# Rescheduling of the feed-forward weight-sum DMAs on the GpSimd queue, with their semaphores

A Trainium2 kernel in raw Bass, reviewed for correctness before it was run.

## The reference

~~~python
import jax, jax.numpy as jnp
from jax import lax
import numpy as np
D_MODEL = 1024
BATCH = 1
SEQ = 512
DEPTH = 1
MIX_WIDTH = D_MODEL
N_BRANCH = 3
CONV_A_K = 3
CONF_K = 31
CHUNK = 128
SGU_HEADS = 8
SGU_HEAD_DIM = MIX_WIDTH // SGU_HEADS
D_FF = 4 * D_MODEL
EPS = 1e-6
IN_COLS = 3 * MIX_WIDTH + 2 * MIX_WIDTH + 2 * MIX_WIDTH + N_BRANCH * D_MODEL
SPLITS = tuple(int(s) for s in np.cumsum([MIX_WIDTH] * 7 + [D_MODEL] * 2))
kernel_name = "hybrid_conv_sgu_gated_block"
def rms_norm(x, g):
    xf = x.astype(jnp.float32)
    y = xf * lax.rsqrt(jnp.mean(xf * xf, axis=-1, keepdims=True) + EPS)
    return (y * g.astype(jnp.float32)).astype(x.dtype)
def layer_norm(x, g, b):
    xf = x.astype(jnp.float32)
    mu = jnp.mean(xf, axis=-1, keepdims=True)
    var = jnp.mean(jnp.square(xf - mu), axis=-1, keepdims=True)
    y = (xf - mu) * lax.rsqrt(var + EPS)
    return (y * g.astype(jnp.float32) + b.astype(jnp.float32)).astype(x.dtype)
def causal_dwconv(x, w):
    k, c = w.shape
    return lax.conv_general_dilated(
        x, w[:, None, :].astype(x.dtype), window_strides=(1,), padding=[(k - 1, 0)],
        dimension_numbers=("NWC", "WIO", "NWC"), feature_group_count=c)
def spatial_gating(u, v, ln_g, ln_b, ws, bs):
    b, s, w = v.shape
    v = layer_norm(v, ln_g, ln_b).reshape(b, s // CHUNK, CHUNK, SGU_HEADS, SGU_HEAD_DIM)
    causal = jnp.tril(jnp.ones((CHUNK, CHUNK), dtype=bool))
    ws_c = jnp.where(causal[None], ws, jnp.zeros_like(ws))
    mixed = jnp.einsum("hts,bcshd->bcthd", ws_c, v) + jnp.transpose(bs)[:, :, None]
    return u * mixed.reshape(b, s, w)
def hybrid_mixer(xn, w_in, conv_a_w, conf_dw_w, conf_dw_b, conf_ln_g, conf_ln_b,
                 sgu_ln_g, sgu_ln_b, sgu_ws, sgu_b, w_branch, w_out):
    z = xn @ w_in
    a_h, a_b, a_c, c_a, c_g, s_u, s_v, g_a, g_c, g_s = jnp.split(z, SPLITS, axis=-1)
    y_a = a_b * causal_dwconv(a_c * a_h, conv_a_w)
    y_c = causal_dwconv(c_a * jax.nn.sigmoid(c_g), conf_dw_w) + conf_dw_b
    y_c = jax.nn.silu(layer_norm(y_c, conf_ln_g, conf_ln_b))
    y_s = spatial_gating(jax.nn.gelu(s_u), jax.nn.gelu(s_v), sgu_ln_g, sgu_ln_b, sgu_ws, sgu_b)
    merged = (jax.nn.sigmoid(g_a) * (y_a @ w_branch[0])
              + jax.nn.sigmoid(g_c) * (y_c @ w_branch[1])
              + jax.nn.sigmoid(g_s) * (y_s @ w_branch[2]))
    return merged @ w_out
def setup_inputs(seed: int = 0) -> dict:
    key = jax.random.key(seed)
    ks = jax.random.split(key, 24)
    n = jax.random.normal
    f32 = jnp.float32
    def gain(k, shape):
        return 1.0 + 0.05 * n(k, shape, f32)
    return {
        "x": n(ks[0], (BATCH, SEQ, D_MODEL), f32),
        "norm_mix_pre": gain(ks[1], (DEPTH, D_MODEL)),
        "norm_mix_post": gain(ks[2], (DEPTH, D_MODEL)),
        "norm_ffn_pre": gain(ks[3], (DEPTH, D_MODEL)),
        "norm_ffn_post": gain(ks[4], (DEPTH, D_MODEL)),
        "w_in": n(ks[5], (DEPTH, D_MODEL, IN_COLS), f32) * D_MODEL ** -0.5,
        "conv_a_w": n(ks[6], (DEPTH, CONV_A_K, MIX_WIDTH), f32) * CONV_A_K ** -0.5,
        "conf_dw_w": n(ks[7], (DEPTH, CONF_K, MIX_WIDTH), f32) * CONF_K ** -0.5,
        "conf_dw_b": 0.02 * n(ks[8], (DEPTH, MIX_WIDTH), f32),
        "conf_ln_g": gain(ks[9], (DEPTH, MIX_WIDTH)),
        "conf_ln_b": 0.02 * n(ks[10], (DEPTH, MIX_WIDTH), f32),
        "sgu_ln_g": gain(ks[11], (DEPTH, MIX_WIDTH)),
        "sgu_ln_b": 0.02 * n(ks[12], (DEPTH, MIX_WIDTH), f32),
        "sgu_ws": n(ks[13], (DEPTH, SGU_HEADS, CHUNK, CHUNK), f32) * CHUNK ** -0.5,
        "sgu_b": 1.0 + 0.1 * n(ks[14], (DEPTH, SGU_HEADS, CHUNK), f32),
        "w_branch": n(ks[15], (DEPTH, N_BRANCH, MIX_WIDTH, D_MODEL), f32) * MIX_WIDTH ** -0.5,
        "w_out": n(ks[16], (DEPTH, D_MODEL, D_MODEL), f32) * D_MODEL ** -0.5,
        "w_ff1": n(ks[17], (DEPTH, D_MODEL, D_FF), f32) * D_MODEL ** -0.5,
        "w_ff2": n(ks[18], (DEPTH, D_FF, D_MODEL), f32) * D_FF ** -0.5,
    }
def reference(x, norm_mix_pre, norm_mix_post, norm_ffn_pre, norm_ffn_post, w_in, conv_a_w,
              conf_dw_w, conf_dw_b, conf_ln_g, conf_ln_b, sgu_ln_g, sgu_ln_b, sgu_ws, sgu_b,
              w_branch, w_out, w_ff1, w_ff2):
    for l in range(DEPTH):
        h = rms_norm(x, norm_mix_pre[l])
        m = hybrid_mixer(h, w_in[l], conv_a_w[l], conf_dw_w[l], conf_dw_b[l], conf_ln_g[l],
                         conf_ln_b[l], sgu_ln_g[l], sgu_ln_b[l], sgu_ws[l], sgu_b[l],
                         w_branch[l], w_out[l])
        x = x + rms_norm(m, norm_mix_post[l])
        h = rms_norm(x, norm_ffn_pre[l])
        f = jnp.square(jax.nn.relu(h @ w_ff1[l])) @ w_ff2[l]
        x = x + rms_norm(f, norm_ffn_post[l])
    return x
_drawn_inputs = setup_inputs
def setup_inputs(seed=0):
    import zlib
    import numpy as np
    out = dict(_drawn_inputs(seed))
    spreads = {}
    factors = {'conf_dw_b': 4.471,
     'conf_ln_g': 2.931,
     'conf_ln_b': 8.0,
     'sgu_ln_g': 4.687,
     'sgu_ln_b': 8.0}
    for name, (base, spread) in spreads.items():
        noise = np.random.default_rng([zlib.crc32(name.encode()), seed]).standard_normal(out[name].shape)
        drawn = base * np.exp(spread * noise) if base else spread * noise
        out[name] = __import__('jax').numpy.asarray(drawn.astype(out[name].dtype))
    for name, factor in factors.items():
        out[name] = (out[name] * factor).astype(out[name].dtype)
    return out
~~~

## The kernel before

This version passed the check below.

Parts that the change does not touch are left out, as marked.

~~~python
from contextlib import ExitStack
import concourse.bass as bass
from concourse import mybir
F32 = mybir.dt.float32
F32R = mybir.dt.float32r
ALU = mybir.AluOpType
ACT = mybir.ActivationFunctionType
P = 128
D = 1024
SEQ = 512
KT = D // P
CH = SEQ // P
HALF = D // 2
CONV_A = 3
CONF_K = 31
PAD = CONF_K - 1
QUARTERS = 4
EPS = 1e-6
ROOT_D = 32
assert ROOT_D ** 2 == D
RING = 4
RAW = 2
WARM = 10
X_LOADS = ((0,), (1,), (2, 3), (4, 5), (6, 7))
SUMSQ_BEFORE = {0: (0, 1), 1: (2, 3)}
NORMED_BEHIND = {3: (0, 1, 2, 3), 4: (4, 5, 6, 7)}
COL_A = 0
COL_CONF = COL_A + CONV_A
COL_CONF_B = COL_CONF + CONF_K
COL_LN_G = COL_CONF_B + 1
COL_LN_B = COL_LN_G + 1
COL_SGU_G = COL_LN_B + 1
COL_SGU_B = COL_SGU_G + 1
COLS = COL_SGU_B + 1
ROW_MIX_POST, ROW_FFN_PRE, ROW_FFN_POST = range(3)
U_V = 0
U_MIX = U_V + 2 * CH
PER_TILE = 6
U_GATE = U_MIX + PER_TILE * KT
U_OUT = U_GATE + 3 * 2 * KT
U_FF = U_OUT + KT
HALF_T = SEQ // 2
UP, DOWN = 0, 1
ORDER = ((1, 2, 5, 3, 6, 7, 4), (5, 1, 2, 3, 6, 7, 4))
PER_BLOCK = 2 * len(ORDER[UP])
PER_QUARTER = 2 * PER_BLOCK
UNITS = U_FF + QUARTERS * PER_QUARTER
BLOCK_UNITS = KT
SET_OF = {1: "11", 2: "12", 4: "22", 5: "22-21", 3: "21+12-11-22", 6: "21-22-11", 7: "11-21"}
X_DONE = {"11": 4, "12": 4, "22": 7, "22-21": 8, "21+12-11-22": 9, "21-22-11": 10, "11-21": 11}
H_ORDER = ("22", "22-21", "11", "12", "21+12-11-22", "21-22-11", "11-21")
H_SLOT = {"22": 4, "22-21": 0, "11-21": 0, "11": 1, "21-22-11": 1, "12": 2, "21+12-11-22": 3}
PLAIN = {1: (0, 0), 2: (1, 0), 3: (1, 1)}
SUMS = (5, 7, 6, 4)
FIRST_BLOCK = {5: (0, 0), 7: (1, 1), 6: (1, 1), 4: (1, 0)}
SECOND_BLOCK = {5: (0, 1), 7: (0, 1)}
SUM_ON_TOP = {6: 5, 4: 6}
MATRICES = 2 * QUARTERS
SLOTS = 10
SUM_BYTES = 8192
def ff_unit(q, f, product, h):
    return U_FF + q * PER_QUARTER + f * PER_BLOCK + 2 * ORDER[f].index(product) + h
def piece_of(u):
    q, n = divmod(u - U_FF, PER_QUARTER)
    f, n = divmod(n, PER_BLOCK)
    return q, f, ORDER[f][n // 2], n % 2
def ff_slot(u):
    return (u - U_FF) % SLOTS
def ff_loads(u):
    many = (u - U_FF) // SLOTS + 1
    return 16 * (U_FF // RAW + many if ff_slot(u) < RAW else many)
def block_at(f, block):
    k_half, n_half = block
    return 2 * (2 * k_half + n_half) if f == UP else CH * n_half + 2 * (1 - k_half)
def sum_at(product):
# ... lines 76 to 80 left out
ON_TOP_OF = {6: 1, 7: 6, 4: 7, 3: 5}
ADDS = {1: (1, 0, 1), 2: (1, 0, 1), 5: (0, 1, -1), 3: (1, 1, -1), 6: (1, 1, -1), 7: (0, 1, -1), 4: (0, 0, 1)}
FIRST_SUMS = tuple((0, product) for product in (5, 1, 3, 4))
def is_read(q, product):
    return product != 2 or q == QUARTERS - 1
def sums_after(q, product, t):
    earlier = sum(2 * is_read(p, n) for p in range(q) for n in ORDER[DOWN])
# ... lines 88 to 91 left out
SOURCE = {"22": "22", "11": "11", "12": "12", "22-21": "22", "11-21": "21", "21-22-11": "11",
          "21+12-11-22": "12"}
FINAL = (2, 3, 0, 1)
SQUARES = ((2, 0), (3, 0), (2, 1), (3, 1), (0, 1), (1, 1), (0, 0), (1, 0))
LAST_PRODUCT = {(1, 0): 2, (1, 1): 6, (0, 1): 7, (0, 0): 4}
TAPS_OWN = (4, 4, 3, 4)
TAPS_NEXT = (3, 3)
N_OWN, N_NEXT = sum(TAPS_OWN), sum(TAPS_NEXT)
N_LATE = CONF_K - 1 - N_OWN - N_NEXT
BLOCKS = ((0, 0), (1, 0), (2, 0), (0, 1), (1, 1), (2, 1), (3, 0), (3, 1))
BLOCK_PIECES = ([(n, piece) for n in range(2) for piece in range(CH - 1)] +
# ... lines 103 to 121 left out
def build(nc, x_d, xt_d, gain_d, units_d, cols_d, rows_d, ws_d, bs_d, out_d):
    kept_d = nc.dram_tensor("mixed_kept", (SEQ, D), F32, kind="Internal").ap()
    sums_d = nc.dram_tensor("weight_sums", (MATRICES * BLOCK_UNITS, P, D), F32, kind="Internal").ap()
    with ExitStack() as ctx:
        place = {}
        def sb(name, shape, dt=F32):
            place[name] = -(-nc.sbuf_base // 32) * 32
            return ctx.enter_context(nc.sbuf_tensor(name, shape, dt))
        def over(name, shape, first, skip=0, dt=F32):
            return nc.alloc_sbuf_tensor_at(name, shape, dt, offset=place[first] + 4 * skip)
        def sem(name):
            return ctx.enter_context(nc.semaphore(name))
# ... lines 134 to 173 left out
        sumsq = sb("sumsq", [P, 6 * CH])
        meansq = sb("meansq", [P, 4 * CH])
        rstd = sb("rstd", [P, 4 * CH])
        power = sb("power", [P, CH])
        gain = sb("gain", [P, KT])
        ps = ctx.enter_context(nc.psum_tensor("ps", [P, 8, 512], F32))
        raw_v = over("raw_v", [P, 2, D], "v_tile")
        raw_d = over("raw_d", [P, 2, D], "conf", 2 * D)
        slots = [raw[:, 0, :], raw[:, 1, :], raw_v[:, 0, :], raw_v[:, 1, :], weighted, row[2],
                 row[0], row[1], raw_d[:, 0, :], raw_d[:, 1, :]]
        def set_over(name, first, skip=0, many=4):
            return over(name, [P, many, CH, HALF_T], first, skip * D, dt=F32R)
        x_plain_hi, x_plain_lo = set_over("x_plain_hi", "b_hi"), set_over("x_plain_lo", "b_lo")
        x_diff_hi, x_diff_lo = set_over("x_diff_hi", "a_hi", 0, 3), set_over("x_diff_lo", "a_lo", 0, 3)
        h_hi, h_lo = set_over("h_hi", "c_hi"), set_over("h_lo", "c_lo")
        h22_hi, h22_lo = set_over("h22_hi", "a_hi", 3, 1), set_over("h22_lo", "a_lo", 3, 1)
        xs_hi, xs_lo = {}, {}
        for n, name in enumerate(("11", "12", "22", "11-21")):
            xs_hi[name], xs_lo[name] = x_plain_hi[:, n], x_plain_lo[:, n]
        for n, name in enumerate(("22-21", "21-22-11", "21+12-11-22")):
            xs_hi[name], xs_lo[name] = x_diff_hi[:, n], x_diff_lo[:, n]
        hs_hi, hs_lo = {}, {}
        for name, n in H_SLOT.items():
            hs_hi[name], hs_lo[name] = (h_hi[:, n], h_lo[:, n]) if n < 4 else (h22_hi[:, 0], h22_lo[:, 0])
        def plain(name, first, skip=0):
            return over(name, [P, CH, HALF_T], first, skip * D)
        x_of = {"11": plain("x11", "b_hi", 3), "12": plain("x12", "b_lo", 3), "21": plain("x21", "y_a"),
                "22-21": plain("x22_21", "conf"), "21-22-11": plain("x_s2", "c_hi", 0),
                "21+12-11-22": plain("x_s4", "c_hi", 1), "11-21": plain("x_s3", "c_hi", 2)}
        h_of = {"22": plain("h22", "duo"), "21": plain("h21", "y_a"), "11": plain("h11", "conf", 0),
                "12": plain("h12", "conf", 1)}
        back = over("back", [P, CH, D], "b_hi")
        end = over("end", [P, 4, D], "b_lo")
        end_row = end[:, 0, :]
        last_weighted = {2: end[:, 1, :], 3: end[:, 2, :], 0: end[:, 3, :], 1: over("end_a", [P, D], "a_hi")}
        raw_loaded = [sem(f"raw_loaded{n}") for n in range(SLOTS)]
        first_copied = [sem(f"first_copied{f}") for f in range(2)]
        two_summed = [sem(f"two_summed{f}") for f in range(2)]
        three_summed = [sem(f"three_summed{f}") for f in range(2)]
        four_summed = [sem(f"four_summed{f}") for f in range(2)]
        x_loaded = [sem(f"x_loaded{n}") for n in range(CH)]
        x_again = sem("x_again")
        gain_loaded = sem("gain_loaded")
        table_ready = sem("table_ready")
        xt_loaded = [sem(f"xt_loaded{n}") for n in range(len(X_LOADS))]
        half_loaded = sem("half_loaded")
        half_hi = sem("half_hi")
        half_lo = sem("half_lo")
        gained_hi = sem("gained_hi")
        gained_lo = sem("gained_lo")
        rstd_spread = sem("rstd_spread")
        row_rstd_ready = sem("row_rstd_ready")
        xn_ready = sem("xn_ready")
        rows_again = sem("rows_again")
        cols_loaded = sem("cols_loaded")
        spatial_loaded = [sem(f"spatial_loaded{n}") for n in range(2)]
        w_hi_ready = sem("w_hi_ready")
        w_lo_ready = sem("w_lo_ready")
        unit_done = sem("unit_done")
        consts_ready = sem("consts_ready")
        cols_scaled = sem("cols_scaled")
        sumsq_ready = sem("sumsq_ready")
        meansq_step = sem("meansq_step")
        rstd_ready = sem("rstd_ready")
        normed = sem("normed")
        turned = sem("turned")
        act_hi_ready = sem("act_hi_ready")
        act_lo_ready = sem("act_lo_ready")
        v_ready = sem("v_ready")
        bn_ready = sem("bn_ready")
        v_rstd_ready = sem("v_rstd_ready")
        v_normed = sem("v_normed")
        pads_ready = sem("pads_ready")
        th_ready = sem("th_ready")
        glu_ready = sem("glu_ready")
        tap0_ready = sem("tap0_ready")
        conf_tap = sem("conf_tap")
# ... lines 251 to 304 left out
        def block_whole(engine, c, half, before, first_unit):
            if c < CH - 1:
                engine.wait_ge(block_done, before + BLOCKS.index((c, half)) + 1)
            else:
                engine.wait_ge(unit_done, first_unit + CH * (half + 1))
        block = ctx.enter_context(nc.Block())
        @block.sync
        def _(sp):
            def load(unit, slot):
                sp.dma_start(raw[:, slot, :], units_d[unit]).then_inc(raw_loaded[slot], 16)
            def x_load(c):
                sp.dma_start(resid[:, c, :], x_d[c * P:(c + 1) * P, :]).then_inc(x_loaded[c], 16)
            def xt_load(n):
                ks = X_LOADS[n]
                sp.dma_start(xt[:, ks[0]:ks[-1] + 1, :], xt_d[ks[0]:ks[-1] + 1].rearrange("k p t -> p k t")
                             ).then_inc(xt_loaded[n], 16)
            sp.dma_start(raw[:, 0, 0:HALF], units_d[0, :, 0:HALF]).then_inc(half_loaded, 16)
            sp.dma_start(raw[:, 0, HALF:], units_d[0, :, HALF:]).then_inc(raw_loaded[0], 16)
            xt_load(2)
            load(1, 1)
            xt_load(3)
            for u in range(RAW, 3 * RAW):
                sp.wait_ge(w_lo_ready, u - RAW + 1)
                load(u, u % RAW)
                if u == RAW:
                    xt_load(4)
                elif u < 2 * RAW + 1:
                    for c in range(CH // 2):
                        x_load(CH // 2 * (u - RAW - 1) + c)
            sp.dma_start(cols[:, :, :], cols_d).then_inc(cols_loaded, 16)
            with sp.Fori(3, U_FF // RAW) as i:
                for slot in range(RAW):
                    sp.wait_ge(w_lo_ready, i * RAW + (slot - RAW + 1))
                    load(i * RAW + slot, slot)
            def ff_load(u):
                q, f, product, h = piece_of(u)
                slot = ff_slot(u)
                if u - U_FF >= SLOTS:
                    sp.wait_ge(w_lo_ready, u - SLOTS + 1)
                elif slot < 2:
                    sp.wait_ge(w_lo_ready, u - RAW + 1)
                elif slot < 4:
                    sp.wait_ge(spatial_done, KT)
                    sp.wait_ge(a_step, 3 * KT)
                    sp.wait_ge(s_step, 3 * KT)
                elif slot < 6:
                    sp.wait_ge(y_c_lo, KT)
                elif slot < 8:
                    sp.wait_ge(mixed_in, 4 * CH)
                else:
                    sp.wait_ge(mixed_kept[CH - 2 + h], 16)
                    sp.wait_ge(sumsq_ready, 4 * CH)
                if product in PLAIN:
                    src = units_d[U_FF + (2 * q + f) * BLOCK_UNITS + block_at(f, PLAIN[product]) + h]
                else:
                    src = sums_d[(2 * q + f) * BLOCK_UNITS + sum_at(product) + h]
                sp.dma_start(slots[slot], src).then_inc(raw_loaded[slot], 16)
            for n in range(4):
                ff_load(U_FF + n)
            for f in range(2):
                sp.wait_ge(two_summed[f], 32 * QUARTERS)
                sp.wait_ge(three_summed[f], 16 * QUARTERS)
                sp.wait_ge(four_summed[f], 16 * QUARTERS)
            for n in range(4, 6):
                ff_load(U_FF + n)
            for c in range(CH):
                if c == CH - 1:
                    for n in range(6, 8):
                        ff_load(U_FF + n)
                sp.wait_ge(mixed_in, 4 * c + 4)
                sp.dma_start(kept_d[c * P:(c + 1) * P, :], resid[:, c, :]).then_inc(mixed_kept[c], 16)
            for u in range(U_FF + 8, UNITS):
                ff_load(u)
            sp.wait_ge(unit_done, ff_unit(QUARTERS - 1, UP, 4, 1) + 1)
            for c in range(CH):
                sp.wait_ge(mixed_kept[c], 16)
            sp.dma_start(end_row, rows_d[ROW_FFN_POST:ROW_FFN_POST + 1, :].to_broadcast([P, D])
                         ).then_inc(end_row_loaded, 16)
            sp.dma_start(back[:, :, :], kept_d.rearrange("(c p) n -> p c n", p=P)).then_inc(back_loaded, 16)
            for n, c in enumerate(FINAL):
                for half in range(2):
                    sp.wait_ge(out_ready, 2 * n + half + 1)
                    w = slice(half * HALF, (half + 1) * HALF)
                    sp.dma_start(out_d[c * P:(c + 1) * P, w], by_token[:, c, w]).then_inc(out_stored, 16)
            sp.wait_ge(out_stored, 16 * 2 * CH)
        @block.gpsimd
        def _(pool):
            nc.gpsimd.memset(power[:, :], -0.5).then_inc(consts_ready, 1)
            nc.gpsimd.memset(ident[:, :], 0.0).then_inc(consts_ready, 1)
            nc.gpsimd.memset(mean_of[:, :], 1.0 / D).then_inc(consts_ready, 1)
            nc.gpsimd.memset(ones[:, :].bitcast(F32), 1.0).then_inc(consts_ready, 1)
            pool.wait_ge(consts_ready, 4)
            nc.gpsimd.affine_select(out=ident[:, :], in_=ident[:, :], compare_op=ALU.not_equal,
                                    fill=1.0, base=0, pattern=[[-1, P]],
                                    channel_multiplier=1).then_inc(consts_ready, 1)
            steps = 0
            def inverse_rms(n, column, second=None):
                nonlocal steps
                pool.wait_ge(sumsq_ready, max(column, second or 0) + 1)
                other = 0.0 if second is None else sumsq[:, second:second + 1]
                nc.gpsimd.tensor_scalar(meansq[:, n:n + 1], sumsq[:, column:column + 1], other, EPS,
                                        ALU.add, ALU.add).then_inc(meansq_step, 1)
                steps += 1
                pool.wait_ge(meansq_step, steps)
                nc.gpsimd.tensor_tensor(rstd[:, n:n + 1], meansq[:, n:n + 1], power[:, 0:1],
                                        ALU.pow).then_inc(rstd_ready, 1)
            for c in range(CH):
                inverse_rms(c, c)
            def load_spatial(j, slot):
                pool.dma_start(ws_raw[:, slot, :], ws_d[j]).then_inc(spatial_loaded[slot], 16)
                pool.dma_start(bs_row[:, slot, :],
                               bs_d[j:j + 1, :].to_broadcast([P, P])).then_inc(spatial_loaded[slot], 16)
            def mask_spatial(slot, loads):
                pool.wait_ge(spatial_loaded[slot], loads)
                nc.gpsimd.affine_select(out=ws_raw[:, slot, :], in_=ws_raw[:, slot, :],
                                        compare_op=ALU.is_ge, fill=0.0, base=0, pattern=[[1, P]],
                                        channel_multiplier=-1).then_inc(ws_masked, 1)
            for j in range(2):
                load_spatial(j, j)
            pool.wait_ge(bn_ready, 3 * CH)
            nc.gpsimd.tensor_scalar(v_rstd[:, 0, :], mv[:, :, 1], 1.0, EPS, ALU.mult,
                                    ALU.add).then_inc(v_rstd_ready, 1)
            pool.wait_ge(v_rstd_ready, 1)
            nc.gpsimd.tensor_tensor(v_rstd[:, 1, :], v_rstd[:, 0, :], power[:, :],
                                    ALU.pow).then_inc(v_rstd_ready, 1)
            def sum_of(m, product):
                at = m * BLOCK_UNITS + sum_at(product)
                return sums_d[at:at + 2].rearrange("h p n -> (h p) n")
            def two_blocks(m):
                q, f = divmod(m, 2)
                pool.wait_ge(first_copied[f], 16 * len(SUMS) * (q + 1))
                for product, block in SECOND_BLOCK.items():
                    at = U_FF + m * BLOCK_UNITS + block_at(f, block)
                    pool.dma_start(sum_of(m, product), units_d[at:at + 2].rearrange("h p n -> (h p) n"),
                                   accum_op=ALU.add, max_dma_last_dim=SUM_BYTES).then_inc(two_summed[f], 16)
            def three_blocks(m):
                q, f = divmod(m, 2)
                pool.wait_ge(two_summed[f], 32 * (q + 1))
                pool.dma_start(sum_of(m, 6), sum_of(m, 5), accum_op=ALU.add, max_dma_last_dim=SUM_BYTES).then_inc(three_summed[f], 16)
            def four_blocks(m):
                q, f = divmod(m, 2)
                pool.wait_ge(three_summed[f], 16 * (q + 1))
                pool.dma_start(sum_of(m, 4), sum_of(m, 6), accum_op=ALU.add, max_dma_last_dim=SUM_BYTES).then_inc(four_summed[f], 16)
            for j in range(KT):
                if j >= 2:
                    pool.wait_ge(s_step, 3 * (j - 1))
                    load_spatial(j, j % 2)
                mask_spatial(j % 2, 32 * (j // 2 + 1))
                if j >= 2:
                    four_blocks(j - 2)
                if j >= 1:
                    three_blocks(j - 1)
                two_blocks(j)
            four_blocks(MATRICES - 2)
            three_blocks(MATRICES - 1)
            four_blocks(MATRICES - 1)
            for j in range(KT):
                pool.wait_ge(conf_tap, KT * (N_OWN + N_NEXT) + N_LATE * (j + 1))
                if j == 0:
                    pool.wait_ge(s_step, 3 * KT)
                    nc.gpsimd.tensor_copy(u_act[:, :], conf[:, j, :]).then_inc(chan_sum, 1)
                else:
                    pool.wait_ge(chan_sum, j)
                    nc.gpsimd.tensor_tensor(u_act[:, :], u_act[:, :], conf[:, j, :],
                                            ALU.add).then_inc(chan_sum, 1)
            for j in range(1, KT):
                pool.wait_ge(squared, j + 1)
                if j > 1:
                    pool.wait_ge(sq_sum, j - 1)
                nc.gpsimd.tensor_tensor(nrm[:, 0, :], nrm[:, 0, :], nrm[:, j, :],
                                        ALU.add).then_inc(sq_sum, 1)
            for c in range(CH):
                inverse_rms(CH + 2 * c, CH + 3 * c, CH + 3 * c + 1)
                inverse_rms(CH + 2 * c + 1, CH + 3 * c + 2)
            for n, c in enumerate(FINAL):
                first = min(SQUARES.index((c, half)) for half in range(2))
                pool.wait_ge(sumsq_ready, 4 * CH + first + 1)
                nc.gpsimd.tensor_scalar(meansq[:, 3 * CH + n:3 * CH + n + 1],
                                        sumsq[:, 4 * CH + first:4 * CH + first + 1], EPS, 0.0,
                                        ALU.add, ALU.add).then_inc(meansq_step, 1)
        @block.scalar
        def _(act):
            def copy_hi(dst, src, scale=1.0):
                return nc.scalar.activation(dst, src, ACT.Copy, scale=scale)
            def split_hi(u, into=None, free=True):
                act.wait_ge(raw_loaded[u.raw], u.loads())
                if free and u.first >= RING:
                    act.wait_ge(unit_done, u.times(1, 1 - RING))
                copy_hi(w_hi[:, u.ring, :] if into is None else into,
                        raw[:, u.raw, :]).then_inc(w_hi_ready, 1)
            def ff_hi(u, into=None, free=True):
                slot = ff_slot(u)
                act.wait_ge(raw_loaded[slot], ff_loads(u))
                if free:
                    act.wait_ge(unit_done, u + 1 - RING)
                copy_hi(w_hi[:, u % RING, :] if into is None else into, slots[slot]).then_inc(w_hi_ready, 1)
            def after(u):
                act.wait_ge(unit_done, u.times(1, 1))
            def sum_squares(n, src, dump):
                nc.scalar.activation(dump, src, ACT.Square, scale=1 / ROOT_D,
                                     accum_out=sumsq[:, n:n + 1]).then_inc(sumsq_ready, 1)
            act.dma_start(xt[:, 0, :], xt_d[0]).then_inc(xt_loaded[0], 16)
            act.dma_start(gain[:, :], gain_d).then_inc(gain_loaded, 16)
            act.dma_start(xt[:, 1, :], xt_d[1]).then_inc(xt_loaded[1], 16)
            act.wait_ge(consts_ready, 1)
            nc.scalar.activation(sumsq[:, 0:CH], power[:, :], ACT.Copy).then_inc(table_ready, 1)
            def gain_hi(n):
                act.wait_ge(xt_loaded[n], 16)
                for k in X_LOADS[n]:
                    nc.scalar.activation(c_hi[:, k, :], xt[:, k, :], ACT.Copy,
# ... lines 515 to 552 left out
            def copy_first(j, f, product):
                source = j.times(BLOCK_UNITS, U_FF + block_at(f, FIRST_BLOCK[product]))
                into = j.times(BLOCK_UNITS, sum_at(product))
                act.dma_start(sums_d[bass.ds(into, 2)].rearrange("h p n -> (h p) n"),
                              units_d[bass.ds(source, 2)].rearrange("h p n -> (h p) n")
                              ).then_inc(first_copied[f], 16)
            def mix_tile(u, j, b):
# ... lines 560 to 668 left out
            def first_ff(units):
                for n in units:
                    act.wait_ge(unit_done, U_OUT + n + 1)
                    ff_hi(U_FF + n, free=False)
            def part(c):
                return slice(c % 2 * P, (c % 2 + 1) * P)
            def x_turned(c):
# ... lines 676 to 688 left out
                if c >= 2:
                    if c == 2:
                        act.wait_ge(block_done, len(BLOCKS) - 2)
                    if c == 3:
                        act.wait_ge(unit_done, U_FF)
                    act.wait_ge(x_diff, c - 1)
                    copy_hi(xs_hi["22-21"][:, :, part(c)], x_of["22-21"][:, :, part(c)]).then_inc(x_hi_ready, 1)
# ... lines 696 to 734 left out
            def set_hi(q, name):
                copy_hi(hs_hi[name], h_of[SOURCE[name]][:, :, :]).then_inc(set_hi_ready, 1)
            for q in range(QUARTERS):
                done(q, UP, 1, 0)
                if q:
# ... lines 740 to 803 left out
                for product in ORDER[DOWN]:
# ... lines 805 to 814 left out
                    for n, (c, half) in enumerate(SQUARES):
                        if q < QUARTERS - 1 or LAST_PRODUCT[c // 2, half] != product:
                            continue
                        act.wait_ge(mlp_sum, sums_after(q, product, c % 2))
# ... lines 819 to 822 left out
                        if (c, 1 - half) in SQUARES[:n]:
# ... lines 824 to 826 left out
                            nc.scalar.activation(rstd[:, last:last + 1], sumsq[:, 4 * CH + n:4 * CH + n + 1],
                                                 ACT.Sqrt, bias=meansq[:, last:last + 1]).then_inc(end_root, 1)
        @block.vector
        def _(dve):
            def lo(dst, src, hi, scale=None):
# ... lines 832 to 895 left out
            def conf_taps(tile, first, many, before):
                for n in range(many):
# ... lines 898 to 900 left out
                    nc.vector.scalar_tensor_tensor(
                        out=conf[:, tile, :], in0=glu[:, tile, k:k + SEQ],
                        scalar=cols[:, tile, COL_CONF + k:COL_CONF + k + 1], in1=conf[:, tile, :],
                        op0=ALU.mult, op1=ALU.add).then_inc(conf_tap, 1)
            def mix_tile(u, j, b, first):
                tile = j.times(1)
# ... lines 907 to 927 left out
                nc.vector.scalar_tensor_tensor(out=glu[:, tile, PAD:], in0=th, scalar=1.0,
                                               in1=ps[:, 1, :], op0=ALU.add,
                                               op1=ALU.mult).then_inc(glu_ready, 1)
                split_lo(u.plus(1 + RING))
# ... lines 932 to 943 left out
                for k in range(1, CONV_A):
                    if k > 1:
                        dve.wait_ge(a_step, j.times(3, k - 1))
                    nc.vector.scalar_tensor_tensor(
                        out=y_a[:, :], in0=prod[:, k:k + SEQ],
                        scalar=cols[:, tile, COL_A + k:COL_A + k + 1], in1=y_a[:, :],
                        op0=ALU.mult, op1=ALU.add).then_inc(a_step, 1)
                after(u.plus(4))
                dve.wait_ge(a_step, j.times(3, 2))
# ... lines 953 to 960 left out
                nc.vector.scalar_tensor_tensor(out=bias[:, :], in0=ps[:, 7, 0:P],
                                               scalar=cols[:, tile, COL_SGU_B:COL_SGU_B + 1],
                                               in1=bs_row[:, b, :], op0=ALU.mult,
                                               op1=ALU.add).then_inc(s_step, 1)
                dve.wait_ge(s_step, j.times(3, 1))
                by_chunk = "p (c t) -> p c t"
                nc.vector.scalar_tensor_tensor(out=y_s[:, :].rearrange(by_chunk, c=CH),
                                               in0=ps[:, 6, :].rearrange(by_chunk, c=CH),
                                               scalar=cols[:, tile, COL_SGU_G:COL_SGU_G + 1],
                                               in1=bias[:, :].unsqueeze(1).to_broadcast([P, CH, P]),
                                               op0=ALU.mult, op1=ALU.add).then_inc(s_step, 1)
                dve.wait_ge(u_ready, j.times(1, 1))
                dve.wait_ge(s_step, j.times(3, 2))
# ... lines 974 to 985 left out
            def add_branch(u, n, j, b, first=False):
# ... lines 987 to 991 left out
                nc.vector.scalar_tensor_tensor(out=into, in0=duo[:, b, :], scalar=1.0,
                                               in1=ps[:, 2 * b + 1, :], op0=ALU.add,
                                               op1=ALU.mult).then_inc(gated, 1)
                if not first:
                    dve.wait_ge(gated, n.times(1, 1))
                    nc.vector.tensor_tensor(merged[:, j.times(1), :], merged[:, j.times(1), :],
                                            y_a[:, :], ALU.add).then_inc(merged_ready, 1)
            with dve.Fori(0, KT // 2) as i:
                for b in range(2):
# ... lines 1001 to 1012 left out
            for j in range(KT):
# ... lines 1014 to 1021 left out
                if j == 5:
                    dve.wait_ge(stat_done, 2)
                    nc.vector.tensor_scalar(y_s[:, :], ps[:, 5, :], EPS, None, ALU.add).then_inc(var_step, 1)
                    dve.wait_ge(var_step, 1)
                    nc.vector.reciprocal(y_s[:, :], y_s[:, :]).then_inc(var_step, 1)
# ... lines 1027 to 1032 left out
                for t in SILU_TILES.get(j, ()):
                    dve.wait_ge(silu_th, t + 1)
                    nc.vector.scalar_tensor_tensor(out=nrm[:, t, :], in0=conf[:, t, :], scalar=1.0,
                                                   in1=nrm[:, t, :], op0=ALU.add,
                                                   op1=ALU.mult).then_inc(silu, 1)
                for t in SILU_TILES.get(j, ()):
# ... lines 1039 to 1053 left out
            def part(c):
                return slice(c % 2 * P, (c % 2 + 1) * P)
            def x_lo(name, done, at=slice(0, HALF_T)):
                dve.wait_ge(x_hi_ready, done)
                lo(xs_lo[name][:, :, at], x_of[name][:, :, at], xs_hi[name][:, :, at]).then_inc(x_lo_ready, 1)
            def x_turned(c):
                if c < 2:
# ... lines 1061 to 1074 left out
            for c in range(CH):
# ... lines 1076 to 1084 left out
                nc.vector.scalar_tensor_tensor(out=resid[:, c, :], in0=by_token[:, c, :],
                                               scalar=rstd[:, CH + 2 * c:CH + 2 * c + 1],
                                               in1=resid[:, c, :], op0=ALU.mult,
                                               op1=ALU.add).then_inc(mixed_in, 1)
                dve.wait_ge(mixed_in, 4 * c + 3)
                nc.vector.tensor_tensor(by_token[:, c, :], resid[:, c, :], row[1],
# ... lines 1091 to 1093 left out
                if c == CH - 1:
                    ff_lo(U_FF + 2)
                dve.wait_ge(rstd_ready, CH + 2 * c + 2)
                dve.wait_ge(mixed_in, 4 * c + 4)
# ... lines 1098 to 1100 left out
                for n in {CH - 2: (0, 1), CH - 1: (3,)}.get(c, ()):
                    ff_lo(U_FF + n)
            def minus(dst, first, second):
                return nc.vector.scalar_tensor_tensor(out=dst[:, :, :], in0=first[:, :, :], scalar=-1.0,
# ... lines 1105 to 1111 left out
            def join(q, product, name, h=None):
                bank = up_bank(q, product)
                if h is None:
                    at, src = h_of[name][:, :, :], ps[:, bank:bank + 2, :].rearrange("p b (e t) -> p (b e) t", e=2)
                else:
                    at = h_of[name][:, 2 * h:2 * h + 2, :]
                    src = ps[:, bank + h, :].rearrange("p (e t) -> p e t", e=2)
                nc.vector.tensor_tensor(at, src, at, ALU.add).then_inc(joined, 1)
            def set_lo(q, name):
                dve.wait_ge(set_hi_ready, len(H_ORDER) * q + H_ORDER.index(name) + 1)
# ... lines 1122 to 1127 left out
            def add_product(q, product, t):
# ... lines 1129 to 1135 left out
                else:
                    nc.vector.tensor_tensor(y, y, src, ALU.add if sign > 0 else ALU.subtract
                                            ).then_inc(mlp_sum, 1)
            def weigh(c, half):
                nc.vector.tensor_tensor(last_weighted[c][:, half_of(half)], by_token[:, c, half_of(half)],
                                        end_row[:, half_of(half)], ALU.mult).then_inc(out_weighted, 1)
            def finish(n, halves=(0, 1)):
# ... lines 1143 to 1148 left out
                for half in halves:
                    nc.vector.scalar_tensor_tensor(out=by_token[:, c, half_of(half)],
                                                   in0=last_weighted[c][:, half_of(half)],
                                                   scalar=scale,
                                                   in1=back[:, c, half_of(half)], op0=ALU.mult,
                                                   op1=ALU.add).then_inc(out_ready, 1)
            for q in range(QUARTERS):
                done(q, UP, 1, 0)
                split_behind(q, UP, 1, 0)
# ... lines 1158 to 1239 left out
                for n, product in enumerate(ORDER[DOWN]):
# ... lines 1241 to 1244 left out
                    if last_set:
                        set_lo(q, last_set)
                    if q == QUARTERS - 1 and product == 6:
                        for c in (2, 3):
                            weigh(c, 0)
                    if q == QUARTERS - 1 and product == 7:
                        dve.wait_ge(out_weighted, 4)
                        finish(0)
                    if q == QUARTERS - 1 and product == 4:
                        dve.wait_ge(mlp_sum, sums_after(q, product, 0))
                        weigh(0, 0)
# ... lines 1256 to 1261 left out
                    for h in range(2):
                        if q == QUARTERS - 1 and product == 6:
                            dve.wait_ge(mlp_sum, sums_after(q, product, 1))
                            weigh(2 + h, 1)
                        split_behind(q, DOWN, product, h)
                    if product == 5:
                        for t in range(2):
                            add_product(q, product, t)
                    if q < QUARTERS - 1:
                        continue
                    if product == 2:
# ... lines 1273 to 1282 left out
            finish(3)
        @block.tensor
        def _(pe):
            def products(bank, left_hi, left_lo, right_hi, right_lo, first, final, on_top=False):
# ... lines 1287 to 1318 left out
            def turn(n, c, banks):
                pe.wait_ge(normed, n + 1)
                for g in range(2):
                    for k in range(4):
                        at = (4 * g + k) * P
                        mm = nc.tensor.transpose(ps[:, banks + g, k * P:(k + 1) * P],
                                                 by_token[:, c, at:at + P], ident[:, :])
                    mm.then_inc(turned, 1)
            def resident_products(first_unit, hi, low, second_hi, second_lo, before_piece, between):
# ... lines 1328 to 1446 left out
            def down_tile(q, product, t):
                hi, low = hs_hi[SET_OF[product]], hs_lo[SET_OF[product]]
                again = on(product) or (product == 2 and q > 0)
                at = slice(t * P, (t + 1) * P)
                for k in range(CH):
                    u = ff_unit(q, DOWN, product, k // 2)
                    w = slice(k % 2 * HALF, (k % 2 + 1) * HALF)
                    mm = products(down_bank(q, product) + t, hi[:, k, at], low[:, k, at],
                                  w_hi[:, u % RING, w], w_lo[:, u % RING, w], k == 0 and not again,
                                  k == CH - 1, again)
# ... lines 1457 to 1468 left out
            def down_bank_free(q, product, t):
# ... lines 1470 to 1473 left out
                elif on(product):
                    pe.wait_ge(mlp_sum, sums_after(q, ON_TOP_OF[product], t))
            for q in range(QUARTERS):
                for product in ORDER[UP]:
                    for h in range(2):
# ... lines 1479 to 1491 left out
SILU_TILES = {5: (0,), 6: (1, 2, 3), 7: (4, 5, 6, 7)}
def resident(buffer, n):
    return buffer[:, 2 * n:2 * n + 2, :].rearrange("p k t -> p (k t)")
def kernel(x, norm_mix_pre, norm_mix_post, norm_ffn_pre, norm_ffn_post, w_in, conv_a_w, conf_dw_w,
# ... lines 1496 to 1509 left out
    units = [token_units(s_v), interleave(c_g, c_a, a_h, a_c, a_b, s_u), interleave(g_a, w_branch[0]),
             interleave(g_s, w_branch[2]), interleave(g_c, w_branch[1]), token_units(w_out)]
    for q in range(QUARTERS):
        up = w_ff1[:, q * D:(q + 1) * D].reshape(2, CH, P, 2, 2, 2, P)
        units += [up.transpose(0, 3, 4, 2, 5, 1, 6).reshape(-1, P, D), token_units(w_ff2[q * D:(q + 1) * D])]
# ... lines 1515 to 1526 left out
    }
    arrays = {name: np.ascontiguousarray(a) for name, a in arrays.items()}
    nc = bacc.Bacc("TRN2", target_bir_lowering=False, num_devices=1)
    ins = [nc.dram_tensor(name, a.shape, F32, kind="ExternalInput").ap() for name, a in arrays.items()]
    out = nc.dram_tensor("y_out", (SEQ, D), F32, kind="ExternalOutput").ap()
# ... lines 1532 to 1535 left out
~~~

## The change

The block sums of the feed-forward weights are built in DRAM by accumulating DMAs issued from GpSimd. The change spreads them over more of the mixer: the sums for product 5 stay beside the spatial tiles, those for products 7 and 6 move beside the channel sums of the conformer branch, and those for product 4 follow the squares. Product 7 gets its own semaphore, `side_summed`, so the chain 5, 6, 4 no longer waits for a sum it does not use. The values and the order of additions into each sum stay the same.

~~~diff
--- before.py
+++ after.py
@@ -208,8 +208,9 @@
         last_weighted = {2: end[:, 1, :], 3: end[:, 2, :], 0: end[:, 3, :], 1: over("end_a", [P, D], "a_hi")}
         raw_loaded = [sem(f"raw_loaded{n}") for n in range(SLOTS)]
         first_copied = [sem(f"first_copied{f}") for f in range(2)]
         two_summed = [sem(f"two_summed{f}") for f in range(2)]
+        side_summed = [sem(f"side_summed{f}") for f in range(2)]
         three_summed = [sem(f"three_summed{f}") for f in range(2)]
         four_summed = [sem(f"four_summed{f}") for f in range(2)]
         x_loaded = [sem(f"x_loaded{n}") for n in range(CH)]
         x_again = sem("x_again")
@@ -361,9 +362,10 @@
                 sp.dma_start(slots[slot], src).then_inc(raw_loaded[slot], 16)
             for n in range(4):
                 ff_load(U_FF + n)
             for f in range(2):
-                sp.wait_ge(two_summed[f], 32 * QUARTERS)
+                sp.wait_ge(two_summed[f], 16 * QUARTERS)
+                sp.wait_ge(side_summed[f], 16 * QUARTERS)
                 sp.wait_ge(three_summed[f], 16 * QUARTERS)
                 sp.wait_ge(four_summed[f], 16 * QUARTERS)
             for n in range(4, 6):
                 ff_load(U_FF + n)
@@ -429,37 +431,35 @@
                                     ALU.pow).then_inc(v_rstd_ready, 1)
             def sum_of(m, product):
                 at = m * BLOCK_UNITS + sum_at(product)
                 return sums_d[at:at + 2].rearrange("h p n -> (h p) n")
-            def two_blocks(m):
+            def two_blocks(m, product, summed):
                 q, f = divmod(m, 2)
                 pool.wait_ge(first_copied[f], 16 * len(SUMS) * (q + 1))
-                for product, block in SECOND_BLOCK.items():
-                    at = U_FF + m * BLOCK_UNITS + block_at(f, block)
-                    pool.dma_start(sum_of(m, product), units_d[at:at + 2].rearrange("h p n -> (h p) n"),
-                                   accum_op=ALU.add, max_dma_last_dim=SUM_BYTES).then_inc(two_summed[f], 16)
+                at = U_FF + m * BLOCK_UNITS + block_at(f, SECOND_BLOCK[product])
+                pool.dma_start(sum_of(m, product), units_d[at:at + 2].rearrange("h p n -> (h p) n"),
+                               accum_op=ALU.add, max_dma_last_dim=SUM_BYTES).then_inc(summed[f], 16)
             def three_blocks(m):
                 q, f = divmod(m, 2)
-                pool.wait_ge(two_summed[f], 32 * (q + 1))
-                pool.dma_start(sum_of(m, 6), sum_of(m, 5), accum_op=ALU.add, max_dma_last_dim=SUM_BYTES).then_inc(three_summed[f], 16)
+                pool.wait_ge(two_summed[f], 16 * (q + 1))
+                pool.dma_start(sum_of(m, 6), sum_of(m, 5), accum_op=ALU.add,
+                               max_dma_last_dim=SUM_BYTES).then_inc(three_summed[f], 16)
             def four_blocks(m):
                 q, f = divmod(m, 2)
                 pool.wait_ge(three_summed[f], 16 * (q + 1))
-                pool.dma_start(sum_of(m, 4), sum_of(m, 6), accum_op=ALU.add, max_dma_last_dim=SUM_BYTES).then_inc(four_summed[f], 16)
+                pool.dma_start(sum_of(m, 4), sum_of(m, 6), accum_op=ALU.add,
+                               max_dma_last_dim=SUM_BYTES).then_inc(four_summed[f], 16)
             for j in range(KT):
                 if j >= 2:
                     pool.wait_ge(s_step, 3 * (j - 1))
                     load_spatial(j, j % 2)
                 mask_spatial(j % 2, 32 * (j // 2 + 1))
-                if j >= 2:
-                    four_blocks(j - 2)
-                if j >= 1:
-                    three_blocks(j - 1)
-                two_blocks(j)
-            four_blocks(MATRICES - 2)
-            three_blocks(MATRICES - 1)
-            four_blocks(MATRICES - 1)
+                if j:
+                    two_blocks(j - 1, 5, two_summed)
+            two_blocks(MATRICES - 1, 5, two_summed)
             for j in range(KT):
+                two_blocks(j, 7, side_summed)
+                three_blocks(j)
                 pool.wait_ge(conf_tap, KT * (N_OWN + N_NEXT) + N_LATE * (j + 1))
                 if j == 0:
                     pool.wait_ge(s_step, 3 * KT)
                     nc.gpsimd.tensor_copy(u_act[:, :], conf[:, j, :]).then_inc(chan_sum, 1)
@@ -472,8 +472,10 @@
                 if j > 1:
                     pool.wait_ge(sq_sum, j - 1)
                 nc.gpsimd.tensor_tensor(nrm[:, 0, :], nrm[:, 0, :], nrm[:, j, :],
                                         ALU.add).then_inc(sq_sum, 1)
+            for m in range(MATRICES):
+                four_blocks(m)
             for c in range(CH):
                 inverse_rms(CH + 2 * c, CH + 3 * c, CH + 3 * c + 1)
                 inverse_rms(CH + 2 * c + 1, CH + 3 * c + 2)
             for n, c in enumerate(FINAL):
~~~

## The check

The check is the build for the chip, then a run in the instruction-level simulator with its race detector on. The run must end, and the outputs must be finite and agree with the reference within bounds. The ways it can end:

A. it passes
B. a data race: two accesses to the same memory (SBUF, PSUM or DRAM) that nothing orders, a PSUM bank conflict among them
C. a semaphore race: a wait that different increments can meet, or an increment or clear that is not ordered with a wait and can change what the wait sees
D. deadlock or hang: instructions wait on each other for ever, whether the build finds the cycle, the simulator stops, or the run times out
E. NaN or inf turns up in an output or on the way
F. wrong values: finite, but they differ from the reference by more than the check allows
G. a read of memory that was never written or still holds another tile's data, or an access out of bounds
H. the build refuses the kernel: no space, an operand or instruction that the hardware rules do not allow, or a check of the builder such as low-precision accumulation
I. the chip stops the program with an error

## The review, before the run

**Completion counts of the chained sums (least trusted).** `two_summed[f]` now gets 16 from each product 5 DMA, for m = f, f+2, f+4, f+6. All eight of these DMAs are issued before the first `three_blocks`: seven by `two_blocks(j - 1, 5, two_summed)` in the spatial loop, the eighth just behind it. Between m = 0 and m = 2 the pool waits only on `first_copied`, `s_step` and `spatial_loaded`. No wait there shows that the m = 0 accumulate has landed through its own semaphore `two_summed`.

`three_blocks(0)` then does `pool.wait_ge(two_summed[f], 16 * (q + 1))`, which is a wait for 16. Four DMAs worth 64 in total have been issued on that semaphore by then. If none of them is known to have landed by then, any of them, or a mixture of their partial increments, can satisfy it. The same holds for m = 2 (32 of 64) and m = 4 (48 of 64). In that case only the wait for 64 names a definite set.

The Trainium skill's page "DMA: Bandwidth & Descriptors" says two DMAs in flight must not share a semaphore this way. It adds that sharing one queue does not order their completions. The DMA behind the wait reads `sum_of(m, 5)`, exactly the bytes whose arrival would then be in doubt.

The old schedule avoided this. In trip j it issued `four_blocks(j - 2)`, `three_blocks(j - 1)`, `two_blocks(j)`. The wait for m's sums came in trip m+1, and the next DMA on the same parity came in trip m+2. Each wait therefore asked for everything issued so far (32, 64, …). Two semaphores by parity sufficed because of that.

**`three_summed` repeats the pattern.** All eight `three_blocks` are issued in the channel-sum loop. The first `four_blocks` comes after the squares loop and waits for 16 of 64. The `conf_tap`, `chan_sum` and `squared` waits in between make early completion likely but order nothing.

**`first_copied`.** The wait for m moved from trip m to trip m+1, behind `mask_spatial` of tile m+1. The masking of tile m+1 therefore no longer holds ScalarE's copies for m+2 behind that wait; at best the masking of tile m+2 does. Whether `copy_first` in tile m+2 runs before its use of the mask is in lines not shown. This is a second possible semaphore race of the same kind.

**SP totals.** Each parity receives 4 × 16 on `two_summed`, `side_summed`, `three_summed` and `four_summed`. SP waits for `16 * QUARTERS` = 64 on each. These are full totals, so later reads of `sums_d` are safe if the sums are right. `side_summed` has no intermediate wait, so it is sound.

**Loads before those waits.** `ff_load(U_FF + n)` for n in 0..3 covers products 1 and 2, both in `PLAIN`. They read `units_d`, not the sums.

**Deadlock.** SP now waits until after the squares loop. The pool's path there needs `conf_tap`, `s_step` and `squared`, which belong to the mixer, and every mixer unit is loaded before `U_FF`. `inverse_rms` comes after `four_blocks`, which needs nothing from SP. No cycle found.

**Values and addresses.** `SECOND_BLOCK` is indexed for 5 and 7, both present. Product 6 adds sum 5 and product 4 adds sum 6, as before. If completions fall in issue order the numbers are unchanged.

**Memory and build.** The moved DMAs go DRAM to DRAM, so no SBUF or PSUM tile changes owner. Shapes, dtype and `max_dma_last_dim` are unchanged, and two more semaphores are a small addition. More accumulating DMAs can be outstanding, but each destination is distinct within a stage.

A simulated run may well deliver the DMAs in order with right values. The race detector is the obstacle, because these waits do not identify their increments. The alternatives are that it reports the unordered read of the sum as a data race, or that it treats one queue's completions as ordered and passes.

A 0.20, B 0.11, C 0.61, D 0.03, E 0.01, F 0.02, G 0.01, H 0.01, I 0.00

Forecast: C

## The result

The version failed with a semaphore race.

~~~text
SemaphoreRace: Pool (I-551) waits for semaphore $116 three_summed0 >= 16, which can be met by Pool (I-477) (incremented it to 16) and also by Pool (I-519) (incremented it to 64): on hardware the wait may pass after either.
~~~

## The repair

A later version passed the same check. Against the failing version:

~~~diff
--- before.py
+++ after.py
@@ -428,30 +428,31 @@
                                     ALU.add).then_inc(v_rstd_ready, 1)
             pool.wait_ge(v_rstd_ready, 1)
             nc.gpsimd.tensor_tensor(v_rstd[:, 1, :], v_rstd[:, 0, :], power[:, :],
                                     ALU.pow).then_inc(v_rstd_ready, 1)
             def sum_of(m, product):
                 at = m * BLOCK_UNITS + sum_at(product)
                 return sums_d[at:at + 2].rearrange("h p n -> (h p) n")
             def two_blocks(m, product, summed):
                 q, f = divmod(m, 2)
-                pool.wait_ge(first_copied[f], 16 * len(SUMS) * (q + 1))
+                copies = len(SUMS) * (q + 1 if product == 5 else QUARTERS)
+                pool.wait_ge(first_copied[f], 16 * copies)
                 at = U_FF + m * BLOCK_UNITS + block_at(f, SECOND_BLOCK[product])
                 pool.dma_start(sum_of(m, product), units_d[at:at + 2].rearrange("h p n -> (h p) n"),
                                accum_op=ALU.add, max_dma_last_dim=SUM_BYTES).then_inc(summed[f], 16)
             def three_blocks(m):
-                q, f = divmod(m, 2)
-                pool.wait_ge(two_summed[f], 16 * (q + 1))
+                f = m % 2
+                pool.wait_ge(two_summed[f], 16 * QUARTERS)
                 pool.dma_start(sum_of(m, 6), sum_of(m, 5), accum_op=ALU.add,
                                max_dma_last_dim=SUM_BYTES).then_inc(three_summed[f], 16)
             def four_blocks(m):
-                q, f = divmod(m, 2)
-                pool.wait_ge(three_summed[f], 16 * (q + 1))
+                f = m % 2
+                pool.wait_ge(three_summed[f], 16 * QUARTERS)
                 pool.dma_start(sum_of(m, 4), sum_of(m, 6), accum_op=ALU.add,
                                max_dma_last_dim=SUM_BYTES).then_inc(four_summed[f], 16)
             for j in range(KT):
                 if j >= 2:
                     pool.wait_ge(s_step, 3 * (j - 1))
                     load_spatial(j, j % 2)
                 mask_spatial(j % 2, 32 * (j // 2 + 1))
                 if j:
                     two_blocks(j - 1, 5, two_summed)
~~~

## Which parts matter

Each of these was run through the same check:

- only the part of the repair at lines 437 to 437 (from `pool.wait_ge(first_copied[f], 16 * len(SUMS) * (q + 1))`) of the failing version: failed with a semaphore race, as before
- only the part of the repair at lines 442 to 443 (from `q, f = divmod(m, 2)`) of the failing version: failed with a semaphore race, as before
- only the part of the repair at lines 447 to 448 (from `q, f = divmod(m, 2)`) of the failing version: passed the check

## Why

**The fault.** The change moved all eight `three_blocks(j)` calls into the channel-sum loop and all eight `four_blocks(m)` calls behind the squares loop. The wait in `four_blocks` kept its old per-matrix count:

`pool.wait_ge(three_summed[f], 16 * (q + 1))`

With `q, f = divmod(m, 2)`, `three_summed[0]` receives 16 from the DMAs for m = 0, 2, 4 and 6, which is 64 in all. In program order all four are issued before Pool's first wait on that semaphore. That wait, in `four_blocks(0)`, has q = 0 and so asks for 16.

**The message.** It matches this arithmetic. "incremented it to 16" is the first DMA on the semaphore (m = 0), and "incremented it to 64" is the fourth (m = 6). The instruction numbers agree: I-519 minus I-477 is 42. From trip 1 on, a trip of the channel-sum loop makes seven Pool calls: two in `two_blocks`, two in `three_blocks`, then `conf_tap`, `chan_sum` and the add. Trip 0 also makes seven, with `s_step` and the copy as its last two. Six trips make 42.

Between the DMA for m = 0 and the wait, Pool waits on `first_copied`, `two_summed`, `conf_tap`, `s_step`, `chan_sum`, `squared` and `sq_sum`. None of these is raised by a `three_blocks` DMA or by another DMA issued after one on the Pool queue; `chan_sum` and `sq_sum` come from Pool's own adds and copy, whose completion says nothing of a DMA. So the wait for 16 does not identify which DMA met it.

In the old schedule each `four_blocks` wait was for the newest increment of its parity. Trip j ran `four_blocks(j - 2)` before `three_blocks(j - 1)`, and the next increment on the same semaphore came in trip j + 1.

**What repairs it.** The part at lines 447 to 448, `pool.wait_ge(three_summed[f], 16 * QUARTERS)`, passes the check alone. It asks for 64, which only all four DMAs together can supply. That cures this wait, because after it every `three_blocks` DMA of that parity has landed. It cannot stall, since all eight `three_blocks` DMAs are issued earlier on the same engine.

**What the check does not need.** The part at line 437 and the part at lines 442 to 443 each fail alone, and neither is needed for the pass.

Line 437 changes nothing in effect. Product 5 for m = 6 and m = 7 has already waited for 256 on each `first_copied`, before any product 7 DMA is issued.

Lines 442 to 443 are different. `two_summed[0]` also has four DMAs issued before `three_blocks(0)` waits for 16, yet the checker accepts this. One reading fits. After the product 5 DMA for m = 0 (trip 1), trip 2 issues `load_spatial(2, 0)` on the same queue, and `mask_spatial` waits for it. The same holds for every product 5 DMA up to m = 5. The only ones without a later awaited load are m = 6 and m = 7, whose own waits ask for the full 64. If the checker takes one queue's completions in order, the smaller counts are already known to be met.

After the last `load_spatial` no such observed DMA exists, so `three_summed` gets no cover. That the checker works this way is an inference; the runs do not settle it.

## On a chip

Yes in principle. The Trainium skill's page "DMA: Bandwidth & Descriptors" says that engine increments from later DMAs can fill the count before an earlier DMA has landed, so `four_blocks(0)` could read an incomplete product 6 sum and give finite wrong weights. The same page asks for one semaphore per in-flight slot, which `three_summed` does not give; whether the `two_summed` waits could miss on a chip is not settled here. No chip run is shown, and the long work between issue and wait makes an actual miss on `three_summed` unlikely.

## The review in hindsight

The letter was right. The deciding step was counting what is outstanding at the wait: "All eight `three_blocks` are issued in the channel-sum loop. The first `four_blocks` comes after the squares loop and waits for 16 of 64." It also judged correctly that the waits in between "order nothing".

The ranking was off. The review put `two_summed` first as least trusted and treated `three_summed` as a repetition. The run of the `four_blocks` part alone passed, so the checker does not object to the `two_summed` waits. The step "No wait there shows that the m = 0 accumulate has landed" lists `spatial_loaded` but does not ask whether a later load on the same queue might count as evidence in the checker's model. The skill page's rule of one semaphore per in-flight slot still speaks against relying on such a wait where the DMAs on it are in flight together.

The `first_copied` suspicion came to nothing: the passing part run leaves that wait unchanged.

## What to carry to other kernels

When DMAs that share a semaphore are moved ahead of their waits, recount for each wait how many increments can already be in flight. A per-item count such as `16 * (q + 1)` does not by itself show that the awaited item has landed once something newer has been issued on that semaphore. After batching, wait for the batch total, as the passing part run did on `three_summed` with `16 * QUARTERS`, or follow the skill page and give each DMA in flight its own semaphore. A pass of the checker on a similar wait does not show that the wait is safe on a chip.
